# A change to a kernel

A Trainium2 kernel in Tile for eight cores. Each change is traced through the code before it is run; then its result is given, and at the end why.

## The inputs

From the reference program:

~~~python
D_MODEL = 1024
BATCH = 1
SEQ = 256
DEPTH = 2
N_A_LAYERS = DEPTH // 2
N_B_LAYERS = DEPTH - N_A_LAYERS
N_DENSE = (DEPTH + 1) // 2
N_MOE = DEPTH // 2
HEAD_DIM = 64
N_HEADS = D_MODEL // HEAD_DIM
LORA_DECAY = 64
LORA_ICLR = 64
LORA_VRES = 32
LORA_GATE = 160
GN_EPS = 64e-5
LN_EPS = 1e-5
MOBA_BLOCK = 256
MOBA_TOPK = 3
QUERY_CHUNK = 64
D_FF = 2816
N_EXPERTS = 8
TOP_K_EXPERTS = 2
D_FF_EXPERT = 3584
DEEPNORM_ALPHA = (2.0 * DEPTH) ** 0.25
DEEPNORM_BETA = (8.0 * DEPTH) ** -0.25
kernel_name = 'rwkv7_moba_yoco_deepnorm_moe'
~~~

The reference program's inputs, by name, type and shape, before any split over the cores:

~~~text
x: bfloat16 [1, 256, 1024]
rwkv_mu: bfloat16 [1, 6, 1024]
rwkv_w_rkv: bfloat16 [1, 3, 1024, 1024]
rwkv_w_out: bfloat16 [1, 1024, 1024]
rwkv_decay_w0: bfloat16 [1, 1024]
rwkv_decay_w1: bfloat16 [1, 1024, 64]
rwkv_decay_w2: bfloat16 [1, 64, 1024]
rwkv_iclr_a0: bfloat16 [1, 1024]
rwkv_iclr_a1: bfloat16 [1, 1024, 64]
rwkv_iclr_a2: bfloat16 [1, 64, 1024]
rwkv_vres_v0: bfloat16 [0, 1024]
rwkv_vres_v1: bfloat16 [0, 1024, 32]
rwkv_vres_v2: bfloat16 [0, 32, 1024]
rwkv_gate_g1: bfloat16 [1, 1024, 160]
rwkv_gate_g2: bfloat16 [1, 160, 1024]
rwkv_k_k: bfloat16 [1, 1024]
rwkv_k_a: bfloat16 [1, 1024]
rwkv_r_k: bfloat16 [1, 16, 64]
rwkv_gn_g: bfloat16 [1, 1024]
rwkv_gn_b: bfloat16 [1, 1024]
moba_w_k: bfloat16 [1024, 1024]
moba_w_v: bfloat16 [1024, 1024]
moba_w_q: bfloat16 [1, 1024, 1024]
moba_w_o: bfloat16 [1, 1024, 1024]
ffn_w_gate: bfloat16 [1, 1024, 2816]
ffn_w_up: bfloat16 [1, 1024, 2816]
ffn_w_down: bfloat16 [1, 2816, 1024]
moe_router: bfloat16 [1, 1024, 8]
moe_w_gate: bfloat16 [1, 8, 1024, 3584]
moe_w_up: bfloat16 [1, 8, 1024, 3584]
moe_w_down: bfloat16 [1, 8, 3584, 1024]
ln_g: bfloat16 [2, 2, 1024]
ln_b: bfloat16 [2, 2, 1024]
~~~

## The kernel

This version passes the check below. Parts that the changes do not touch are left out, as marked.

~~~python
import concourse.bass as bass
from concourse import mybir
BF = mybir.dt.bfloat16
F32 = mybir.dt.float32
A = mybir.AluOpType
AF = mybir.ActivationFunctionType
AX = mybir.AxisListType
GROUPS = [list(range(8))]
ALPHA = 4.0 ** 0.25
KAPPA = 0.6065306597126334 / 2.0
GN_EPS = 64e-5
# ... lines 12 to 18 stand in the diff
        "rwkv_w_out": (None, None, C8),
        "rwkv_decay_w0": (None, C8),
        "rwkv_decay_w2": (None, None, C8),
        "rwkv_iclr_a0": (None, C8),
        "rwkv_iclr_a2": (None, None, C8),
        "rwkv_gate_g2": (None, None, C8),
        "rwkv_k_k": (None, C8),
        "rwkv_k_a": (None, C8),
        "rwkv_r_k": (None, C8, None),
        "rwkv_gn_g": (None, C8),
        "rwkv_gn_b": (None, C8),
        "moba_w_k": (None, C8),
        "moba_w_v": (None, C8),
        "moba_w_q": (None, None, C8),
        "moba_w_o": (None, None, C8),
        "ffn_w_gate": (None, None, C8),
        "ffn_w_up": (None, None, C8),
        "ffn_w_down": (None, C8, None),
        "moe_w_gate": (None, C8, None, None),
        "moe_w_up": (None, C8, None, None),
        "moe_w_down": (None, C8, None, None),
    }
class Done(Exception):
    pass
def kernel(tc, ins, outs):
    try:
        _kernel(tc, ins, outs)
    except Done:
        pass
def _kernel(tc, ins, outs):
    nc = tc.nc
    V, S, G, T = nc.vector, nc.scalar, nc.gpsimd, nc.tensor
    out = outs[0]
    pid_sp = nc.sync.partition_id()
    pid_g = nc.gpsimd.partition_id()
    def dump(name, ap):
        if DBG == name:
            shp = ap.shape
            n = shp[-1]
# ... lines 58 to 64 stand in the diff
        def sb(shape, dtype=F32, pool=None, name=None):
            uid[0] += 1
            nm = f"{name or 't'}{uid[0]}"
            tag = name if name in BUFS else nm
            return (pool or cur[0]).tile(shape, dtype, name=nm, tag=tag, bufs=BUFS.get(name, 1))
        def psum(shape, dtype=F32):
            return psp.tile(shape, dtype, name="ps", tag="ps")
        ident = sb([128, 128], BF, pool=mp)
        G.memset(ident[:], 1.0)
        G.affine_select(ident[:], ident[:], [[1, 128]], A.is_equal, 0.0, base=0, channel_multiplier=-1)
        blk = sb([128, 128], BF, pool=mp)
        V.memset(blk[:], 0.0)
        V.memset(blk[0:64, 0:64], 1.0)
        V.memset(blk[64:128, 64:128], 1.0)
        cmat = sb([128, 128], BF)
        V.scalar_tensor_tensor(cmat[:], blk[:], -1.0 / 64, ident[:], A.mult, A.add)
        ones = sb([128, 128], BF, pool=mp)
        V.memset(ones[:], 1.0)
        mask_t = sb([128, 2, 256], BF)
        G.memset(mask_t[:], 1.0)
        for q in range(2):
            G.affine_select(mask_t[:, q, 0:128], mask_t[:, q, 0:128], [[1, 128]], A.is_gt, 0.0, base=0, channel_multiplier=-1)
            G.affine_select(mask_t[:, q, 128:256], mask_t[:, q, 128:256], [[1, 128]], A.is_ge, 0.0, base=0, channel_multiplier=-1)
        m32 = sb([128, 128], BF)
        V.memset(m32[:], 0.0)
        m64 = sb([128, 128], BF)
        V.memset(m64[:], 0.0)
        m128 = sb([128, 128], BF)
        V.memset(m128[:], 0.0)
        for q in range(4):
            V.memset(m32[32 * q:32 * q + 32, 32 * q:32 * q + 32], 1.0)
        m32u = sb([128, 128], BF)
        G.affine_select(m32u[:], m32[:], [[1, 128]], A.is_gt, 0.0, base=0, channel_multiplier=-1)
        m32l = sb([128, 128], BF)
        G.affine_select(m32l[:], m32[:], [[-1, 128]], A.is_gt, 0.0, base=0, channel_multiplier=1)
# ... lines 100 to 105 stand in the diff
        V.memset(epsg[:], GN_EPS)
        epsl = sb([128, 1], F32, pool=mp)
        V.memset(epsl[:], LN_EPS)
        onesf = sb([128, 256], F32)
        V.memset(onesf[:], 1.0)
        negm = sb([128, 128], BF, pool=mp)
        G.memset(negm[:], 0.0)
        G.affine_select(negm[:], negm[:], [[-1, 128]], A.is_ge, -1e30, base=0, channel_multiplier=1)
        vec = sb([128, 128], BF)
        V.memset(vec[96:128, :], 0.0)
        xin = sb([128, 2, 1024], BF)
        nc.sync.dma_start(out=xin[:, 0, :], in_=ins["x"][0, 0:128, :])
        nc.scalar.dma_start(out=xin[:, 1, :], in_=ins["x"][0, 128:256, :])
        nc.scalar.dma_start(out=vec[0:48, :], in_=ins["rwkv_mu"][0].rearrange("c (k p) -> (c k) p", p=128))
        nc.scalar.dma_start(out=vec[48:80, :], in_=ins["ln_g"].rearrange("l s (k p) -> (l s k) p", p=128))
        nc.scalar.dma_start(out=vec[80:112, :], in_=ins["ln_b"].rearrange("l s (k p) -> (l s k) p", p=128))
        for i, nm in enumerate(["rwkv_decay_w0", "rwkv_iclr_a0", "rwkv_k_k", "rwkv_k_a", "rwkv_r_k", "rwkv_gn_g", "rwkv_gn_b"]):
            src = ins[nm][:, :] if nm != "rwkv_r_k" else ins[nm].rearrange("a h n -> a (h n)")
            nc.gpsimd.dma_start(out=vec[112 + i:113 + i, :], in_=src)
        nc.sync.dma_start(out=vec[119:123, :], in_=ins["ln_g"][:, :, bass.ds(pid_sp * 128, 128)].rearrange("l s p -> (l s) p"))
        nc.sync.dma_start(out=vec[123:127, :], in_=ins["ln_b"][:, :, bass.ds(pid_sp * 128, 128)].rearrange("l s p -> (l s) p"))
        wl = sb([128, 8, 288], BF)
        nc.sync.dma_start(out=wl[:, :, 0:64], in_=ins["rwkv_decay_w1"][0].rearrange("(k p) f -> p k f", p=128))
        nc.sync.dma_start(out=wl[:, :, 64:128], in_=ins["rwkv_iclr_a1"][0].rearrange("(k p) f -> p k f", p=128))
        nc.sync.dma_start(out=wl[:, :, 128:288], in_=ins["rwkv_gate_g1"][0].rearrange("(k p) f -> p k f", p=128))
        wrkv = sb([128, 3, 8, 128], BF)
        for c in range(3):
            nc.sync.dma_start(out=wrkv[:, c], in_=ins["rwkv_w_rkv"][0, c].rearrange("(k p) f -> p k f", p=128))
        wa2 = sb([128, 128], BF)
        nc.sync.dma_start(out=wa2[0:64, :], in_=ins["rwkv_decay_w2"][0])
        nc.sync.dma_start(out=wa2[64:128, :], in_=ins["rwkv_iclr_a2"][0])
        g2 = sb([128, 2, 128], BF)
        nc.sync.dma_start(out=g2[:, 0, :], in_=ins["rwkv_gate_g2"][0, 0:128, :])
        nc.sync.dma_start(out=g2[0:32, 1, :], in_=ins["rwkv_gate_g2"][0, 128:160, :])
        wout = sb([128, 8, 128], BF, pool=mp)
        nc.sync.dma_start(out=wout[:], in_=ins["rwkv_w_out"][0].rearrange("(k p) f -> p k f", p=128))
        wfg = sb([128, 8, 352], BF, pool=mp)
        nc.sync.dma_start(out=wfg[:], in_=ins["ffn_w_gate"][0].rearrange("(k p) f -> p k f", p=128))
        wfu = sb([128, 8, 352], BF, pool=mp)
        nc.sync.dma_start(out=wfu[:], in_=ins["ffn_w_up"][0].rearrange("(k p) f -> p k f", p=128))
        wfd = sb([128, 3, 1024], BF, pool=mp)
        nc.sync.dma_start(out=wfd[:, 0:2, :], in_=ins["ffn_w_down"][0, 0:256, :].rearrange("(k p) f -> p k f", p=128))
        nc.sync.dma_start(out=wfd[0:96, 2, :], in_=ins["ffn_w_down"][0, 256:352, :])
        wqkv = sb([128, 3, 8, 128], BF, pool=mp)
        for c, nm in enumerate(["moba_w_q", "moba_w_k", "moba_w_v"]):
            src = ins[nm][0] if nm == "moba_w_q" else ins[nm][:, :]
            nc.sync.dma_start(out=wqkv[:, c], in_=src.rearrange("(k p) f -> p k f", p=128))
        wo = sb([128, 8, 128], BF, pool=mp)
        nc.sync.dma_start(out=wo[:], in_=ins["moba_w_o"][0].rearrange("(k p) f -> p k f", p=128))
# ... lines 155 to 160 stand in the diff
            pt = psum([128, 4, 256], BF)
            for k in range(4):
                for t in range(2):
                    kk = half * 4 + k
                    T.transpose(pt[:, k, t * 128:(t + 1) * 128], xin[:, t, kk * 128:(kk + 1) * 128], ident[:])
            if half == 0:
                V.tensor_copy(xT[:, 0:4, 2:258], pt[:])
            else:
                S.copy(xT[:, 4:8, 2:258], pt[:])
        pv = psum([128, 128], BF)
        T.transpose(pv[:], vec[:], ident[:])
        vt = sb([128, 128], F32, pool=mp)
        V.tensor_copy(vt[:], pv[:])
        vh = sb([128, 8], F32)
        V.tensor_scalar(vh[:, 0:4], vt[:, 112:116], 0.5, None, A.mult)
        V.tensor_scalar(vh[:, 4:5], vt[:, 115:116], -0.5, 1.0, A.mult, A.add)
        def col(i):
            return vt[:, i:i + 1]
        xo = sb([128, 256], BF, pool=mp)
        G.tensor_copy(xo[:], xT[:, bass.ds(pid_g, 1), 2:258])
        xx = sb([128, 8, 256], BF)
        V.tensor_tensor(xx[:, 0:4], xT[:, 0:4, 1:257], xT[:, 0:4, 2:258], A.subtract)
        V.tensor_tensor(xx[:, 4:8], xT[:, 4:8, 1:257], xT[:, 4:8, 2:258], A.subtract)
# ... lines 184 to 186 left out
        for c, (lo, hi) in enumerate([(0, 64), (64, 128), (128, 288)]):
            G.tensor_tensor(wlm[:, :, lo:hi], wl[:, :, lo:hi], mub[:, c, :].unsqueeze(2).broadcast_to([128, 8, hi - lo]), A.mult)
        xm = sb([128, 3, 8, 256], BF)
        for c in range(3):
            for k in range(8):
                V.scalar_tensor_tensor(xm[:, c, k], xx[:, k], col(c * 8 + k), xT[:, k, 2:258], A.mult, A.add)
        def lora(lo, m):
            p = psum([128, 256])
# ... lines 195 to 201 left out
        S.activation(hl[0:64, :], p1[0:64, :], AF.Tanh)
        V.tensor_copy(hl[64:128, :], p1[64:128, :])
        pzw = psum([128, 256])
        T.matmul(pzw[:], lhsT=wa2[0:64, :], rhs=hl[0:64, :], start=True, stop=True)
        pza = psum([128, 256])
        T.matmul(pza[:], lhsT=wa2[64:128, :], rhs=hl[64:128, :], start=True, stop=True)
        thw = sb([128, 256])
        S.activation(thw[:], pzw[:], AF.Tanh, bias=vh[:, 0:1], scale=0.5)
        tha = sb([128, 256])
        S.activation(tha[:], pza[:], AF.Tanh, bias=vh[:, 1:2], scale=0.5)
        pg0 = lora(128, 128)
        pg1 = lora(256, 32)
        hg = sb([128, 2, 256], BF)
        S.activation(hg[:, 0], pg0[:], AF.Tanh, scale=0.5)
        S.activation(hg[0:32, 1], pg1[0:32], AF.Tanh, scale=0.5)
        hg2 = sb([128, 2, 256], BF)
        V.tensor_scalar(hg2[:, 0], hg[:, 0], 0.5, 0.5, A.mult, A.add)
        V.tensor_scalar(hg2[0:32, 1], hg[0:32, 1], 0.5, 0.5, A.mult, A.add)
        pg = psum([128, 256])
        T.matmul(pg[:], lhsT=g2[:, 0], rhs=hg2[:, 0], start=True, stop=False)
        T.matmul(pg[:], lhsT=g2[0:32, 1], rhs=hg2[0:32, 1], start=False, stop=True)
        gT = sb([128, 256])
        S.copy(gT[:], pg[:])
        cs = sb([128, 260])
        V.memset(cs[:, 0:1], 0.0)
        V.tensor_tensor_scan(cs[:, 1:257], thw[:], onesf[:], 0.0, A.add, A.add)
        cb = sb([128, 8])
        cmid = cs[:, 0:256].rearrange("p (c i) -> p c i", c=2)[:, :, 64]
# ... lines 230 to 236 stand in the diff
            S.activation(ea[:, c, 0:129], cs[:, 128 * c:128 * c + 129], AF.Exp, bias=cb[:, c:c + 1], scale=-KAPPA)
            S.activation(en[:, c], cs[:, 128 * c + 1:128 * c + 129], AF.Exp, bias=cb[:, 2 + c:3 + c], scale=KAPPA)
        ff = sb([128, 1])
        S.activation(ff[:], cb[:, 4:5], AF.Exp, scale=KAPPA)
        def proj(c):
            p = psum([128, 256])
            for k in range(8):
                T.matmul(p[:], lhsT=wrkv[:, c, k], rhs=xm[:, c, k], start=(k == 0), stop=(k == 7))
            return p
        pr, pk, pvv = proj(0), proj(1), proj(2)
        v3 = lambda ap: ap.rearrange("p (c i) -> p c i", c=2)
        sq = sb([128, 256], BF)
        S.activation(sq[:], pk[:], AF.Square, scale=col(114))
        pss = psum([128, 256])
        T.matmul(pss[:], lhsT=blk[:], rhs=sq[:], start=True, stop=True)
        ss = sb([128, 256])
        V.tensor_scalar(ss[:], pss[:], 1e-24, None, A.max)
        lnk = sb([128, 256])
        S.activation(lnk[:], ss[:], AF.Ln)
        rn = sb([128, 256])
        S.activation(rn[:], lnk[:], AF.Exp, scale=-0.5)
        kkn = sb([128, 256])
        V.scalar_tensor_tensor(kkn[:], pk[:], col(114), rn[:], A.mult, A.mult)
# ... lines 260 to 263 left out
        V.tensor_scalar(aa[:], tha[:], 0.5, 0.5, A.mult, A.add)
# ... lines 265 to 269 left out
        V.tensor_scalar(tk[:], tha[:], vh[:, 3:4], vh[:, 4:5], A.mult, A.add)
# ... lines 271 to 276 left out
        V.scalar_tensor_tensor(rkb[:], pr[:], col(116), k2[:], A.mult, A.mult)
        vT = sb([128, 256], BF)
        S.copy(vT[:], pvv[:])
        ptv = psum([128, 2, 128], BF)
        for t in range(2):
            T.transpose(ptv[:, t], vT[:, t * 128:(t + 1) * 128], ident[:])
        Vt = sb([128, 2, 128], BF)
        S.copy(Vt[:], ptv[:])
        psb = psum([128, 256])
# ... lines 286 to 288 left out
        V.tensor_scalar(bon[:], bon[:], col(118), None, A.add)
        D = sb([128, 4, 128], BF)
        M1 = sb([128, 4, 128], BF)
        M2 = sb([128, 4, 128], BF)
        DT = sb([128, 4, 128], BF)
        bc4 = lambda m, n: m[:].unsqueeze(1).broadcast_to([128, n, 128])
        AbT = sb([128, 2, 3, 256], BF)
        AkT = sb([128, 2, 3, 256], BF)
        for h in range(2):
            hp = slice(64 * h, 64 * h + 64)
            pl = psum([128, 2, 128])
            for c in range(2):
                T.matmul(pl[:, c], lhsT=AR[hp, c, 0], rhs=BK[hp, 0, c], start=True, stop=True)
            V.tensor_tensor(D[:, 2 * h:2 * h + 2], pl[:], bc4(m32l, 2), A.mult)
            V.tensor_tensor(M1[:, 2 * h:2 * h + 2], pl[:], bc4(m64, 2), A.mult)
            V.tensor_tensor(M2[:, 2 * h:2 * h + 2], pl[:], bc4(m128, 2), A.mult)
            for c in range(2):
                pa = psum([128, 2, 256])
                arf = AR[hp, c].rearrange("p q i -> p (q i)")
                T.matmul(pa[:, 0], lhsT=BK[hp, 0, c], rhs=arf, start=True, stop=True)
                T.matmul(pa[:, 1], lhsT=BK[hp, 1, c], rhs=arf, start=True, stop=True)
                V.tensor_tensor(DT[:, 2 * h + c], pa[:, 0, 0:128], m32u[:], A.mult)
                V.tensor_tensor(AbT[:, h, c], pa[:, 0], mask_t[:, 0], A.mult)
                V.tensor_tensor(AkT[:, h, c], pa[:, 1], mask_t[:, 0], A.mult)
            pa = psum([128, 2, 256])
            arf = AR[hp, 1].rearrange("p q i -> p (q i)")
            T.matmul(pa[:, 0], lhsT=BKf[hp, 0], rhs=arf, start=True, stop=True)
            T.matmul(pa[:, 1], lhsT=BKf[hp, 1], rhs=arf, start=True, stop=True)
            S.copy(AbT[:, h, 2], pa[:, 0])
            S.copy(AkT[:, h, 2], pa[:, 1])
        P, PT = D, DT
        X = sb([128, 4, 128], BF)
        V.tensor_tensor(X[:], DT[:], bc4(ident, 4), A.add)
        for lev in range(4):
            pp = psum([128, 4, 128])
            for m in range(4):
                T.matmul(pp[:, m], lhsT=PT[:, m], rhs=P[:, m], start=True, stop=True)
            Pn = sb([128, 4, 128], BF)
            V.tensor_copy(Pn[:], pp[:])
            if lev < 3:
                pq = psum([128, 4, 128])
                for m in range(4):
                    T.matmul(pq[:, m], lhsT=P[:, m], rhs=PT[:, m], start=True, stop=True)
                PTn = sb([128, 4, 128], BF)
                S.copy(PTn[:], pq[:])
                PT = PTn
            P = Pn
            px = psum([128, 4, 128])
            for m in range(4):
                T.matmul(px[:, m], lhsT=ident[:], rhs=X[:, m], start=True, stop=False)
                T.matmul(px[:, m], lhsT=P[:, m], rhs=X[:, m], start=False, stop=True)
            Xn = sb([128, 4, 128], BF)
            S.copy(Xn[:], px[:])
            X = Xn
        for M in (M1, M2):
            pq = psum([128, 4, 128])
            for m in range(4):
                T.matmul(pq[:, m], lhsT=M[:, m], rhs=X[:, m], start=True, stop=True)
            Q = sb([128, 4, 128], BF)
            V.tensor_copy(Q[:], pq[:])
            ptt = psum([128, 4, 128], BF)
            for m in range(4):
                T.transpose(ptt[:, m], X[:, m], ident[:])
            TT = sb([128, 4, 128], BF)
            S.copy(TT[:], ptt[:])
            px = psum([128, 4, 128])
            for m in range(4):
                T.matmul(px[:, m], lhsT=ident[:], rhs=X[:, m], start=True, stop=False)
                T.matmul(px[:, m], lhsT=TT[:, m], rhs=Q[:, m], start=False, stop=True)
            Xn = sb([128, 4, 128], BF)
            S.copy(Xn[:, 0:2], px[:, 0:2])
            V.tensor_copy(Xn[:, 2:4], px[:, 2:4])
            X = Xn
        U = sb([128, 2, 128], BF)
        for c in range(2):
            pr_ = psum([128, 128])
            for h in range(2):
                hv = slice(64 * h, 64 * h + 64)
                if c == 0:
                    T.matmul(pr_[:, hv], lhsT=AkT[:, h, 0, 0:128], rhs=Vt[:, 0, hv], start=True, stop=True)
                else:
                    T.matmul(pr_[:, hv], lhsT=AkT[:, h, 1, 0:128], rhs=Vt[:, 1, hv], start=True, stop=False)
                    T.matmul(pr_[:, hv], lhsT=AkT[:, h, 2, 0:128], rhs=Vt[:, 0, hv], start=False, stop=False)
                    T.matmul(pr_[:, hv], lhsT=AbT[:, h, 2, 0:128], rhs=U[:, 0, hv], start=False, stop=True)
            Rr = sb([128, 128], BF)
            V.tensor_copy(Rr[:], pr_[:])
            pu = psum([128, 128])
            for h in range(2):
                hv = slice(64 * h, 64 * h + 64)
                T.matmul(pu[:, hv], lhsT=X[:, 2 * h + c], rhs=Rr[:, hv], start=True, stop=True)
            V.tensor_copy(U[:, c], pu[:])
        py = psum([128, 256])
        for h in range(2):
            hv = slice(64 * h, 64 * h + 64)
# ... lines 383 to 386 left out
            T.matmul(py[hv, 128:256], lhsT=Vt[:, 1, hv], rhs=AkT[:, h, 1, 128:256], start=False, stop=False)
            T.matmul(py[hv, 128:256], lhsT=U[:, 1, hv], rhs=AbT[:, h, 1, 128:256], start=False, stop=True)
        ysb = sb([128, 256], BF)
        S.copy(ysb[:], py[:])
        dump("yraw", ysb[:])
        pyc = psum([128, 256])
        T.matmul(pyc[:], lhsT=cmat[:], rhs=ysb[:], start=True, stop=True)
        ysq = sb([128, 256], BF)
        S.activation(ysq[:], pyc[:], AF.Square)
        pvar = psum([128, 256])
        T.matmul(pvar[:], lhsT=blk[:], rhs=ysq[:], start=True, stop=True)
        lv = sb([128, 256])
        S.activation(lv[:], pvar[:], AF.Ln, bias=epsg[:], scale=1.0 / 64)
        rs = sb([128, 256])
        S.activation(rs[:], lv[:], AF.Exp, scale=-0.5)
        yn = sb([128, 256])
        V.tensor_tensor(yn[:], pyc[:], rs[:], A.mult)
        V.scalar_tensor_tensor(yn[:], yn[:], col(117), bon[:], A.mult, A.add)
        yf = sb([128, 256], BF, pool=mp)
# ... lines 406 to 414 stand in the diff
                inc = cc.remote_dma_broadcast_einops(dst[:], src[:], remote_sem=recv, repeat="R P F -> S P R F")
                cc.wait_inc(recv, inc, acquire=[dst[:]])
            return dst
        def alltoall(src, name):
            dst = sb([128, 8, 256], BF, name=name)
            with tc.collective(replica_groups=GROUPS, shared_outs=[dst[:]], sems=1) as cc:
                (recv,) = cc.sems
# ... lines 422 to 463 stand in the diff
            for k in range(8):
                T.matmul(p[:], lhsT=w[:, k], rhs=src[:, k], start=(k == 0), stop=(k == 7))
            return p
        def residual(ho, p):
# ... lines 468 to 489 stand in the diff
            for f in range(3):
                m = fw[f]
                T.matmul(pd[:], lhsT=wfd[0:m, f, d * 128:(d + 1) * 128], rhs=act[0:m, f], start=(f == 0), stop=(f == 2))
            if d % 2 == 0:
# ... lines 494 to 529 stand in the diff
            pe = sb([128, 384], BF)
            sm = sb([128, 2])
            S.activation(pe[:, 0:128], pS[:, 0:128], AF.Exp, bias=nm[:, 0:1], accum_out=sm[:, 0:1])
            S.activation(pe[:, 128:384], pS[:, 128:384], AF.Exp, bias=nm[:, 1:2], accum_out=sm[:, 1:2])
            rc = sb([128, 2])
# ... lines 535 to 611 stand in the diff
                T.transpose(pt[:, k], h4T[:, k, t * 128:(t + 1) * 128], ident[:])
            if t == 0:
                V.tensor_copy(ob4[:, t], pt[:].rearrange("p k c -> p (k c)"))
            else:
                S.copy(ob4[:, t], pt[:].rearrange("p k c -> p (k c)"))
            nc.sync.dma_start(out=out[0, t * 128:(t + 1) * 128, :], in_=ob4[:, t])
~~~

## The check

Each version is built for the chip and then run in the instruction-level simulator with its race detector on. The run must end, and the outputs must be finite and agree with the reference within bounds. A version can fail by a data race, a semaphore race, a deadlock, NaN or inf, wrong values, a read of memory that it has not written, or a refusal by the build. The simulator fills memory that was never written with NaN and refuses most reads of bytes that still belong to an earlier tile. Tile gives a tile its slot at its first write; tiles of one tag take their slots in the order in which the code first writes them, while other ready work may be reordered; a deadlock over slots is found when the kernel is built.

## Change 1, to the kernel above

~~~diff
--- before.py
+++ after.py
@@ -12,7 +12,10 @@
 LN_EPS = 1e-5
 C8 = ("core_a", "core_b", "hbm")
 DBG = None
-BUFS = {"za": 1, "zs": 1, "zc": 1, "hT": 2, "part": 1, "rcv": 1, "ga": 1}
+BUFS = {"za": 1, "zc": 1, "hT": 1, "part": 1, "ga": 1, "P": 1, "PG": 1, "xs": 1, "PGT": 1, "ys": 1, "yt": 1, "th": 2, "sg": 2, "h3k": 1}
+CAP = 96
+N1, N2 = 20, 10
+SYNC = mybir.DependencyInfo(mybir.DependencyClass.Sync, mybir.DependencyReason.DATA)
 def input_shard_spec():
     return {
         "rwkv_w_rkv": (None, None, None, C8),
@@ -58,7 +61,7 @@
             nc.gpsimd.dma_start(out=out[0, 0:shp[0], 0:n], in_=ap)
             raise Done()
     from contextlib import ExitStack
-    with tc.sbuf_pool(name="main", bufs=1) as mp, tc.psum_pool(name="ps", bufs=8) as psp, ExitStack() as late:
+    with tc.sbuf_pool(name="main", bufs=1) as mp, tc.sbuf_pool(name="moe1", bufs=1) as moe1, tc.psum_pool(name="ps", bufs=8) as psp, ExitStack() as late:
         uid = [0]
         early = ExitStack()
         cur = [early.enter_context(tc.sbuf_pool(name="rwkv", bufs=1))]
@@ -100,6 +103,12 @@
         V.memset(m64[32:64, 0:32], 1.0)
         V.memset(m64[96:128, 64:96], 1.0)
         V.memset(m128[64:128, 0:64], 1.0)
+        tri = sb([128, 128], BF, pool=mp)
+        V.tensor_copy(tri[:], mask_t[:, 0, 0:128])
+        iota_i = sb([128, 3 * CAP], mybir.dt.int32)
+        G.iota(iota_i[:], pattern=[[1, 3 * CAP]], base=0, channel_multiplier=0)
+        iota = sb([128, 3 * CAP], F32, pool=mp)
+        G.tensor_copy(iota[:], iota_i[:])
         zero1 = sb([128, 1], F32, pool=mp)
         V.memset(zero1[:], 0.0)
         epsg = sb([128, 1], F32, pool=mp)
@@ -155,6 +164,29 @@
         rtr = sb([128, 8, 9], BF, pool=mp)
         nc.sync.dma_start(out=rtr[:, :, 0:8], in_=ins["moe_router"][0].rearrange("(k p) f -> p k f", p=128))
         nc.sync.dma_start(out=rtr[:, :, 8:9], in_=ins["moe_router"][0, :, bass.ds(pid_sp, 1)].rearrange("(k p) f -> p k f", p=128))
+        chunks = []
+        pools = {}
+        def load_chunk(i, pool=None):
+            pool = pool or moe1
+            tag, bufs = ("w1", N1) if pool is moe1 else ("w2", N2)
+            uid[0] += 1
+            if i < 28:
+                w = pool.tile([128, 8, 256], BF, name=f"w{uid[0]}", tag=tag, bufs=bufs)
+                c = (i // 2) * 256
+                src = ins["moe_w_gate" if i % 2 == 0 else "moe_w_up"][0, 0, :, c:c + 256].rearrange("(k p) f -> p k f", p=128)
+            else:
+                w = pool.tile([128, 2, 1024], BF, name=f"w{uid[0]}", tag=tag, bufs=bufs)
+                c = (i - 28) * 256
+                src = ins["moe_w_down"][0, 0, c:c + 256, :].rearrange("(k p) f -> p k f", p=128)
+            return w, nc.sync.dma_start(out=w[:], in_=src)
+        def load_chunks(n, after=None):
+            for _ in range(n):
+                i = len(chunks)
+                w, dma = load_chunk(i, moe2 if N1 <= i < N1 + N2 else None)
+                chunks.append(w)
+                if after is not None:
+                    tc.add_manual_dep(dma.ins, after.ins.name, SYNC, reason="pace")
+        load_chunks(N1)
         xT = sb([128, 8, 258], BF)
         V.memset(xT[:, :, 0:2], 0.0)
         for half in range(2):
@@ -230,7 +262,6 @@
         V.tensor_scalar(cb[:, 0:2], cmid, KAPPA, None, A.mult)
         V.tensor_scalar(cb[:, 2:4], cmid, -KAPPA, None, A.mult)
         V.tensor_tensor(cb[:, 4:5], cs[:, 64:65], cs[:, 192:193], A.subtract)
-        S.preload_act_table_set("natural_log_exp_and_others")
         ea = sb([128, 2, 132])
         en = sb([128, 2, 128])
         for c in range(2):
@@ -406,9 +437,9 @@
         V.tensor_tensor(yf[:], yn[:], gT[:], A.mult)
         dump("yf", yf[:])
         early.close()
+        moe2 = late.enter_context(tc.sbuf_pool(name="moe2", bufs=1, reuse_waits="tile"))
         cur[0] = late.enter_context(tc.sbuf_pool(name="late", bufs=1, reuse_waits="tile"))
-        moep = cur[0]
-        def allgather(src, name):
+        def broadcast(src, name):
             dst = sb([128, 8, 256], BF, name=name)
             with tc.collective(replica_groups=GROUPS, shared_outs=[dst[:]], sems=1) as cc:
                 (recv,) = cc.sems
@@ -422,42 +453,65 @@
                 inc = cc.remote_dma_broadcast_einops(dst[:], src[:], remote_sem=recv, rearrange="R P S F -> S P R F")
                 cc.wait_inc(recv, inc, acquire=[dst[:]])
             return dst
-        def ln_exchange(z, idx, need_own=True):
+        def exchange_z(z):
             zb = sb([128, 256], BF)
             V.tensor_copy(zb[:], z[:])
-            za = allgather(zb, "za")
-            psm = psum([128, 256])
-            for k in range(8):
-                T.matmul(psm[:], lhsT=ones[:], rhs=za[:, k], start=(k == 0), stop=(k == 7))
-            zs = sb([128, 8, 256], BF, name="zs")
-            S.activation(zs[:, 0:3], za[:, 0:3], AF.Square)
-            V.tensor_tensor(zs[:, 3:8], za[:, 3:8], za[:, 3:8], A.mult)
-            psq = psum([128, 256])
-            for k in range(8):
-                T.matmul(psq[:], lhsT=ones[:], rhs=zs[:, k], start=(k == 0), stop=(k == 7))
-            mean = sb([128, 256], BF)
-            S.mul(mean[:], psm[:], 1.0 / 1024)
-            m2 = sb([128, 256])
-            S.activation(m2[:], psm[:], AF.Square, scale=1.0 / 1024)
-            var = sb([128, 256])
-            V.scalar_tensor_tensor(var[:], psq[:], 1.0 / 1024, m2[:], A.mult, A.subtract)
-            S.activation(var[:], var[:], AF.Ln, bias=epsl[:])
-            rstd = sb([128, 256], BF)
-            S.activation(rstd[:], var[:], AF.Exp, scale=-0.5)
+            sq = sb([128, 256], BF)
+            S.activation(sq[:], z[:], AF.Square)
+            za = sb([128, 8, 256], BF, name="za")
+            pst = psum([128, 4])
+            for t in range(2):
+                T.matmul(pst[:, t:t + 1], lhsT=zb[:, t * 128:(t + 1) * 128], rhs=ones[:, 0:1], start=True, stop=True)
+            for t in range(2):
+                T.matmul(pst[:, 2 + t:3 + t], lhsT=sq[:, t * 128:(t + 1) * 128], rhs=ones[:, 0:1], start=True, stop=True)
+            st = sb([128, 4])
+            V.tensor_copy(st[:], pst[:])
+            sta = sb([128, 8, 4])
+            with tc.collective(replica_groups=GROUPS, shared_outs=[za[:], sta[:]], sems=2) as cc:
+                r1, r2 = cc.sems
+                i1 = cc.remote_dma_broadcast_einops(za[:], zb[:], remote_sem=r1, repeat="R P F -> S P R F")
+                i2 = cc.remote_dma_broadcast_einops(sta[:], st[:], remote_sem=r2, repeat="R P F -> S P R F")
+                cc.wait_inc(r1, i1, acquire=[za[:]])
+                cc.wait_inc(r2, i2, acquire=[sta[:]])
+            red = sb([128, 4])
+            V.tensor_reduce(red[:], sta[:].rearrange("p s q -> p q s"), AX.X, A.add)
+            mm = sb([128, 4])
+            V.tensor_scalar(mm[:], red[:], 1.0 / 1024, None, A.mult)
+            m2 = sb([128, 2])
+            V.tensor_tensor(m2[:], mm[:, 0:2], mm[:, 0:2], A.mult)
+            var = sb([128, 2])
+            V.tensor_tensor(var[:], mm[:, 2:4], m2[:], A.subtract)
+            rn = sb([128, 4])
+            G.tensor_scalar(rn[:, 0:2], var[:], LN_EPS, -0.5, A.add, A.pow)
+            V.scalar_tensor_tensor(rn[:, 2:4], mm[:, 0:2], -1.0, rn[:, 0:2], A.mult, A.mult)
+            return za, rn
+        def layer_norm(z, idx):
+            za, rn = exchange_z(z)
+            return layer_norm_apply(za, rn, z, idx)
+        def layer_norm_apply(za, rn, z, idx):
+            rnb = sb([128, 4], BF)
+            V.tensor_copy(rnb[:], rn[:])
+            pb = psum([128, 2, 256])
+            for q in range(2):
+                for t in range(2):
+                    T.matmul(pb[:, q, t * 128:(t + 1) * 128], lhsT=rnb[:, 2 * q + t:2 * q + t + 1].broadcast_to([128, 128]), rhs=ident[:], start=True, stop=True)
+            rb = sb([128, 2, 256], BF)
+            V.tensor_copy(rb[:, 0], pb[:, 0])
+            S.copy(rb[:, 1], pb[:, 1])
             hT = sb([128, 8, 256], BF, name="hT")
             zc = sb([128, 8, 256], BF, name="zc")
-            for q in range(2):
-                ks = slice(4 * q, 4 * q + 4)
-                V.tensor_tensor(zc[:, ks], za[:, ks], mean[:].unsqueeze(1).broadcast_to([128, 4, 256]), A.subtract)
-                V.tensor_tensor(zc[:, ks], zc[:, ks], rstd[:].unsqueeze(1).broadcast_to([128, 4, 256]), A.mult)
-                for k in range(4 * q, 4 * q + 4):
-                    V.tensor_scalar(hT[:, k], zc[:, k], col(48 + idx * 8 + k), col(80 + idx * 8 + k), A.mult, A.add)
-            ho = None
-            if need_own:
-                ho = sb([128, 256])
-                V.tensor_tensor(ho[:], z[:], mean[:], A.subtract)
-                V.tensor_tensor(ho[:], ho[:], rstd[:], A.mult)
-                V.tensor_scalar(ho[:], ho[:], col(119 + idx), col(123 + idx), A.mult, A.add)
+            for q in range(4):
+                ks = slice(2 * q, 2 * q + 2)
+                V.tensor_tensor(zc[:, ks], za[:, ks], rb[:, 0].unsqueeze(1).broadcast_to([128, 2, 256]), A.mult)
+                V.tensor_tensor(zc[:, ks], zc[:, ks], rb[:, 1].unsqueeze(1).broadcast_to([128, 2, 256]), A.add)
+                for k in range(2 * q, 2 * q + 2):
+                    S.activation(hT[:, k], zc[:, k], AF.Identity, bias=col(80 + idx * 8 + k), scale=col(48 + idx * 8 + k))
+            if z is None:
+                return hT, None
+            ho = sb([128, 256])
+            G.tensor_tensor(ho[:], z[:], rb[:, 0], A.mult)
+            G.tensor_tensor(ho[:], ho[:], rb[:, 1], A.add)
+            G.tensor_scalar(ho[:], ho[:], col(119 + idx), col(123 + idx), A.mult, A.add)
             return hT, ho
         def own_proj(w, src):
             p = psum([128, 256])
@@ -468,22 +522,32 @@
             z = sb([128, 256])
             V.scalar_tensor_tensor(z[:], ho[:], ALPHA, p[:], A.mult, A.add)
             return z
-        ya = allgather(yf, "ga")
+        def silu_mul(dst, g, u, shape):
+            th = sb(shape, name="th")
+            S.activation(th[:], g, AF.Tanh, scale=0.5)
+            sg = sb(shape, name="sg")
+            V.scalar_tensor_tensor(sg[:], th[:], 1.0, g, A.add, A.mult)
+            V.scalar_tensor_tensor(dst, sg[:], 0.5, u, A.mult, A.mult)
+        ya = broadcast(yf, "ga")
         z1 = residual(xo, own_proj(wout, ya))
-        h1T, h1o = ln_exchange(z1, 0)
+        h1T, h1o = layer_norm(z1, 0)
         dump("h1", h1T[:, 0])
         fw = [128, 128, 96]
         act = sb([128, 3, 256], BF)
-        S.preload_act_table_set("silu_and_others")
+        pf = [psum([128, 2, 256]) for f in range(3)]
+        for k in range(8):
+            for f in range(3):
+                for q, w in enumerate((wfg, wfu)):
+                    last = T.matmul(pf[f][0:fw[f], q], lhsT=w[:, k, f * 128:f * 128 + fw[f]], rhs=h1T[:, k], start=(k == 0), stop=(k == 7))
+            if k == 0:
+                load_chunks(5, after=last)
         for f in range(3):
             m = fw[f]
-            pgu = psum([128, 2, 256])
-            for q, w in enumerate((wfg, wfu)):
-                for k in range(8):
-                    T.matmul(pgu[0:m, q], lhsT=w[:, k, f * 128:f * 128 + m], rhs=h1T[:, k], start=(k == 0), stop=(k == 7))
+            th = sb([128, 256])
+            S.activation(th[0:m], pf[f][0:m, 0], AF.Tanh, scale=0.5)
             sg = sb([128, 256])
-            S.activation(sg[0:m], pgu[0:m, 0], AF.Silu)
-            V.tensor_tensor(act[0:m, f], sg[0:m], pgu[0:m, 1], A.mult)
+            V.scalar_tensor_tensor(sg[0:m], th[0:m], 1.0, pf[f][0:m, 0], A.add, A.mult)
+            V.scalar_tensor_tensor(act[0:m, f], sg[0:m], 0.5, pf[f][0:m, 1], A.mult, A.mult)
         part = sb([128, 8, 256], BF, name="part")
         for d in range(8):
             pd = psum([128, 256])
@@ -494,36 +558,41 @@
                 V.tensor_copy(part[:, d], pd[:])
             else:
                 S.copy(part[:, d], pd[:])
-        S.preload_act_table_set("natural_log_exp_and_others")
-        def reduce8(part, name):
-            rcv = alltoall(part, name)
+        def reduce8(part):
+            rcv = alltoall(part, "ga")
             p = psum([128, 256])
             for r in range(8):
                 T.matmul(p[:], lhsT=ident[:], rhs=rcv[:, r], start=(r == 0), stop=(r == 7))
             return p
-        z2 = residual(h1o, reduce8(part, "rcv"))
-        h2T, h2o = ln_exchange(z2, 1)
+        z2 = residual(h1o, reduce8(part))
+        h2T, h2o = layer_norm(z2, 1)
         dump("h2", h2T[:, 0])
-        pq_ = own_proj(wqkv[:, 0], h2T)
+        pq_, pk_, pv_ = psum([128, 256]), psum([128, 256]), psum([128, 2, 128])
+        for k in range(8):
+            T.matmul(pq_[:], lhsT=wqkv[:, 0, k], rhs=h2T[:, k], start=(k == 0), stop=(k == 7))
+            last = T.matmul(pk_[:], lhsT=wqkv[:, 1, k], rhs=h2T[:, k], start=(k == 0), stop=(k == 7))
+            if k == 0:
+                load_chunks(5, after=last)
+        for t in range(2):
+            for k in range(8):
+                T.matmul(pv_[:, t], lhsT=h2T[:, k, t * 128:(t + 1) * 128], rhs=wqkv[:, 2, k], start=(k == 0), stop=(k == 7))
         qT = sb([128, 256], BF)
         S.mul(qT[:], pq_[:], 0.125)
-        pk_ = own_proj(wqkv[:, 1], h2T)
         kT = sb([128, 256], BF)
         V.tensor_copy(kT[:], pk_[:])
-        pv_ = psum([128, 2, 128])
-        for t in range(2):
-            for k in range(8):
-                T.matmul(pv_[:, t], lhsT=h2T[:, k, t * 128:(t + 1) * 128], rhs=wqkv[:, 2, k], start=(k == 0), stop=(k == 7))
         Va = sb([128, 2, 128], BF)
         S.copy(Va[:], pv_[:])
         po = psum([128, 256])
-        for h in range(2):
-            hp = slice(64 * h, 64 * h + 64)
+        HP = [slice(0, 64), slice(64, 128)]
+        pSs, pes, pTs = [], [], []
+        for hp in HP:
             pS = psum([128, 384])
             T.matmul(pS[:, 0:128], lhsT=qT[hp, 0:128], rhs=kT[hp, 0:128], start=True, stop=False)
             T.matmul(pS[:, 0:128], lhsT=ident[:], rhs=negm[:], start=False, stop=True)
             T.matmul(pS[:, 128:384], lhsT=qT[hp, 128:256], rhs=kT[hp, :], start=True, stop=False)
             T.matmul(pS[:, 256:384], lhsT=ident[:], rhs=negm[:], start=False, stop=True)
+            pSs.append(pS)
+        for pS in pSs:
             nm = sb([128, 2])
             V.tensor_reduce(nm[:, 0:1], pS[:, 0:128], AX.X, A.max, negate=True)
             V.tensor_reduce(nm[:, 1:2], pS[:, 128:384], AX.X, A.max, negate=True)
@@ -535,77 +604,136 @@
             V.reciprocal(rc[:], sm[:])
             V.tensor_scalar(pe[:, 0:128], pe[:, 0:128], rc[:, 0:1], None, A.mult)
             V.tensor_scalar(pe[:, 128:384], pe[:, 128:384], rc[:, 1:2], None, A.mult)
+            pes.append(pe)
+        for pe in pes:
             ptp = psum([128, 384], BF)
             for b in range(3):
                 T.transpose(ptp[:, b * 128:(b + 1) * 128], pe[:, b * 128:(b + 1) * 128], ident[:])
             pT = sb([128, 384], BF)
             V.tensor_copy(pT[:], ptp[:])
+            pTs.append(pT)
+        for hp, pT in zip(HP, pTs):
             T.matmul(po[hp, 0:128], lhsT=Va[:, 0, hp], rhs=pT[:, 0:128], start=True, stop=True)
             T.matmul(po[hp, 128:256], lhsT=Va[:, 0, hp], rhs=pT[:, 128:256], start=True, stop=False)
             T.matmul(po[hp, 128:256], lhsT=Va[:, 1, hp], rhs=pT[:, 256:384], start=False, stop=True)
         ob = sb([128, 256], BF)
         S.copy(ob[:], po[:])
-        oa = allgather(ob, "ga")
+        oa = broadcast(ob, "ga")
         z3 = residual(h2o, own_proj(wo, oa))
-        h3T, h3o = ln_exchange(z3, 2)
+        h3T, h3o = layer_norm(z3, 2)
         dump("h3", h3T[:, 0])
         pl = psum([128, 2, 16])
         for t in range(2):
             for k in range(8):
                 T.matmul(pl[:, t, 0:9], lhsT=h3T[:, k, t * 128:(t + 1) * 128], rhs=rtr[:, k], start=(k == 0), stop=(k == 7))
+        h3k = sb([128, 2, 1024], BF, name="h3k")
+        for t in range(2):
+            pt = psum([128, 8, 128], BF)
+            for k in range(8):
+                T.transpose(pt[:, k], h3T[:, k, t * 128:(t + 1) * 128], ident[:])
+            S.copy(h3k[:, t], pt[:].rearrange("p k c -> p (k c)"))
         lg = sb([128, 2, 16])
         V.tensor_copy(lg[:, :, 0:9], pl[:, :, 0:9])
         top = sb([128, 2, 8])
         for t in range(2):
             V.max(top[:, t], lg[:, t, 0:8])
+        ssel = sb([128, 2, 1], BF)
+        V.tensor_tensor(ssel[:], lg[:, :, 8:9], top[:, :, 1:2], A.is_ge)
+        ppos = psum([128, 4])
+        T.matmul(ppos[:, 0:1], lhsT=tri[:], rhs=ssel[:, 0], start=True, stop=True)
+        T.matmul(ppos[:, 1:2], lhsT=ones[:], rhs=ssel[:, 0], start=True, stop=False)
+        T.matmul(ppos[:, 1:2], lhsT=tri[:], rhs=ssel[:, 1], start=False, stop=True)
+        T.matmul(ppos[:, 2:3], lhsT=ones[:], rhs=ssel[:, 0], start=True, stop=False)
+        T.matmul(ppos[:, 2:3], lhsT=ones[:], rhs=ssel[:, 1], start=False, stop=True)
+        pos = sb([128, 4])
+        V.tensor_copy(pos[:, 0:3], ppos[:, 0:3])
+        cnt = sb([128, 1], mybir.dt.int32)
+        V.tensor_copy(cnt[:], pos[:, 2:3])
         ex = sb([128, 2, 2])
         V.tensor_tensor(ex[:, :, 0:1], lg[:, :, 8:9], top[:, :, 0:1], A.subtract)
         V.tensor_tensor(ex[:, :, 1:2], top[:, :, 1:2], top[:, :, 0:1], A.subtract)
-        sel = sb([128, 2, 1])
-        V.tensor_tensor(sel[:], lg[:, :, 8:9], top[:, :, 1:2], A.is_ge)
         S.activation(ex[:], ex[:], AF.Exp)
         den = sb([128, 2, 1])
         V.tensor_scalar(den[:], ex[:, :, 1:2], 1.0, None, A.add)
         V.reciprocal(den[:], den[:])
-        V.tensor_tensor(sel[:], sel[:], ex[:, :, 0:1], A.mult)
-        gate = sb([128, 2, 1], BF)
-        V.tensor_tensor(gate[:], sel[:], den[:], A.mult)
-        pgb = psum([128, 256])
-        for t in range(2):
-            T.matmul(pgb[:, t * 128:(t + 1) * 128], lhsT=gate[:, t].broadcast_to([128, 128]), rhs=ident[:], start=True, stop=True)
-        gbc = sb([128, 256])
-        V.tensor_copy(gbc[:], pgb[:])
-        dump("gate", gbc[:])
-        S.preload_act_table_set("silu_and_others")
-        actm = sb([128, 28, 256], BF)
-        WG = [None] * 28
-        for f in range(28):
-            if f % 4 == 0:
-                wg = moep.tile([128, 8, 512], BF, name="wg", tag="wg", bufs=2)
-                wu = moep.tile([128, 8, 512], BF, name="wu", tag="wu", bufs=2)
-                nc.sync.dma_start(out=wg[:], in_=ins["moe_w_gate"][0, 0, :, f * 128:f * 128 + 512].rearrange("(k p) f -> p k f", p=128))
-                nc.sync.dma_start(out=wu[:], in_=ins["moe_w_up"][0, 0, :, f * 128:f * 128 + 512].rearrange("(k p) f -> p k f", p=128))
-            j = (f % 4) * 128
-            pgu = psum([128, 2, 256])
-            for q, w in enumerate((wg, wu)):
-                for k in range(8):
-                    T.matmul(pgu[:, q], lhsT=w[:, k, j:j + 128], rhs=h3T[:, k], start=(k == 0), stop=(k == 7))
-            sg = moep.tile([128, 256], F32, name="sg", tag="sg", bufs=3)
-            S.activation(sg[:], pgu[:, 0], AF.Silu)
-            V.tensor_tensor(actm[:, f], sg[:], pgu[:, 1], A.mult)
-        S.preload_act_table_set("natural_log_exp_and_others")
-        wd = moep.tile([128, 28, 1024], BF, name="wd", tag="wd", bufs=1)
-        for f in range(0, 28, 4):
-            nc.sync.dma_start(out=wd[:, f:f + 4], in_=ins["moe_w_down"][0, 0, f * 128:f * 128 + 512, :].rearrange("(k p) f -> p k f", p=128))
+        gate = sb([128, 2, 1])
+        V.tensor_tensor(gate[:], ex[:, :, 0:1], den[:], A.mult)
+        sself = sb([128, 2, 1])
+        V.tensor_copy(sself[:], ssel[:])
+        V.tensor_tensor(gate[:], sself[:], gate[:], A.mult)
         part2 = sb([128, 8, 256], BF, name="part")
-        for d in range(8):
-            pd = psum([128, 256])
-            for f in range(28):
-                T.matmul(pd[:], lhsT=wd[:, f, d * 128:(d + 1) * 128], rhs=actm[:, f], start=(f == 0), stop=(f == 27))
-            V.tensor_tensor(part2[:, d], pd[:], gbc[:], A.mult)
-        z4 = residual(h3o, reduce8(part2, "rcv"))
-        h4T, _ = ln_exchange(z4, 3, need_own=False)
-        ob4 = sb([128, 2, 1024], BF)
+        actm = sb([128, 28, CAP], BF)
+        def moe_pass(off, get_gu, get_d, first):
+            P = sb([128, 2, CAP], BF, name="P")
+            PG = sb([128, 2, CAP], BF, name="PG")
+            for t in range(2):
+                V.tensor_scalar(P[:, t], iota[:, off:off + CAP], pos[:, t:t + 1], sself[:, t], A.is_equal, A.mult)
+            pxs = [psum([128, 4, CAP]) for _ in range(2)]
+            xs = sb([128, 8, CAP], BF, name="xs")
+            for hf in range(2):
+                for d in range(4):
+                    for t in range(2):
+                        kk = hf * 4 + d
+                        T.matmul(pxs[hf][:, d], lhsT=h3k[:, t, kk * 128:(kk + 1) * 128], rhs=P[:, t], start=(t == 0), stop=(t == 1))
+                if hf == 0:
+                    V.tensor_copy(xs[:, 0:4], pxs[0][:])
+                else:
+                    S.copy(xs[:, 4:8], pxs[1][:])
+            for t in range(2):
+                V.tensor_scalar(PG[:, t], iota[:, off:off + CAP], pos[:, t:t + 1], gate[:, t], A.is_equal, A.mult)
+            for fp in range(14):
+                wg, wu = get_gu(fp)
+                pgu = psum([128, 2, 2, CAP])
+                for j in range(2):
+                    for q, w in enumerate((wg, wu)):
+                        for k in range(8):
+                            T.matmul(pgu[:, q, j], lhsT=w[:, k, j * 128:(j + 1) * 128], rhs=xs[:, k], start=(k == 0), stop=(k == 7))
+                silu_mul(actm[:, 2 * fp:2 * fp + 2], pgu[:, 0], pgu[:, 1], [128, 2, CAP])
+            ppg = psum([128, 2, 128], BF)
+            for t in range(2):
+                T.transpose(ppg[0:CAP, t], PG[:, t], ident[:])
+            PGT = sb([128, 256], BF, name="PGT")
+            V.tensor_copy(PGT[0:CAP], ppg[0:CAP].rearrange("p t c -> p (t c)"))
+            py_ = [psum([128, 4, CAP]) for _ in range(2)]
+            for fp in range(14):
+                wd = get_d(fp)
+                for j in range(2):
+                    f = 2 * fp + j
+                    for d in range(8):
+                        T.matmul(py_[d // 4][:, d % 4], lhsT=wd[:, j, d * 128:(d + 1) * 128], rhs=actm[:, f], start=(f == 0), stop=(f == 27))
+            ys = sb([128, 8, CAP], BF, name="ys")
+            V.tensor_copy(ys[:, 0:4], py_[0][:])
+            S.copy(ys[:, 4:8], py_[1][:])
+            pyt = psum([128, 8, 128], BF)
+            for d in range(8):
+                T.transpose(pyt[0:CAP, d], ys[:, d], ident[:])
+            yt = sb([128, 8, 128], BF, name="yt")
+            V.tensor_copy(yt[0:CAP, 0:4], pyt[0:CAP, 0:4])
+            S.copy(yt[0:CAP, 4:8], pyt[0:CAP, 4:8])
+            for d in range(4):
+                pd = psum([128, 2, 256])
+                for e in range(2):
+                    T.matmul(pd[:, e], lhsT=yt[0:CAP, 2 * d + e], rhs=PGT[0:CAP], start=True, stop=True)
+                dst = part2[:, 2 * d:2 * d + 2]
+                if not first:
+                    V.tensor_tensor(dst, pd[:], dst, A.add)
+                elif d % 2 == 0:
+                    V.tensor_copy(dst, pd[:])
+                else:
+                    S.copy(dst, pd[:])
+        load_chunks(42 - len(chunks))
+        moe_pass(0, lambda fp: (chunks[2 * fp], chunks[2 * fp + 1]), lambda fp: chunks[28 + fp], True)
+        n = nc.values_load(cnt[0:1, 0:1], min_val=0, max_val=256)
+        with tc.If(n > CAP):
+            for off in (CAP, 2 * CAP):
+                def gu(fp):
+                    return load_chunk(2 * fp)[0], load_chunk(2 * fp + 1)[0]
+                moe_pass(off, gu, lambda fp: load_chunk(28 + fp)[0], False)
+        z4 = residual(h3o, reduce8(part2))
+        za4, rn4 = exchange_z(z4)
+        dump("z4", z4[:])
+        h4T, _ = layer_norm_apply(za4, rn4, None, 3)
+        ob4 = sb([128, 2, 1024], BF, name="h3k")
         for t in range(2):
             pt = psum([128, 8, 128], BF)
             for k in range(8):
~~~

### Trace

1. The hunks, in order.
 - `BUFS`: drops `zs` and `rcv`, sets `hT` to 1, adds `P, PG, xs, PGT, ys, yt, th, sg, h3k`; adds `CAP = 96`, `N1, N2 = 20, 10`.
 - Pool `moe1`; constants `tri`, `iota` in `mp`.
 - `load_chunk(s)`: 42 weight chunks of 4096 bytes per partition, tags `w1` (20) and `w2` (10), DMAs on `nc.sync`.
 - Activation-table preloads removed.
 - Pool `moe2`; `allgather` renamed `broadcast`.
 - `exchange_z`: two broadcasts, two semaphores; `layer_norm_apply`.
 - Dense FFN: three banks `pf[f]`, loop order k, f, q.
 - Attention: q, k, v projections and head loops regrouped.
 - Router: prefix positions `ppos`, gates, `h3k`.
 - `moe_pass`: gather by `P`, expert, scatter by `PGT`; repeated under `tc.If(n > CAP)`; `ob4` takes tag `h3k`.

2. Chunk slots. `load_chunks(N1)` fills `w1` with chunks 0 to 19. Two calls of `load_chunks(5, after=last)` put chunks 20 to 29 in `w2`. `load_chunks(42 - len(chunks))` puts 30 to 41 in `w1` again. Can chunk 30 wait for ever for chunk 0? Chunk 0 is read only by `get_gu(0)`, which needs `xs` and no late chunk. Its release follows the fp=0 matmuls. Chunk 41 takes the slot of chunk 11, last read at fp=5. The down loop reads 28 and 29 in `w2`, then 30 onward. No cycle appears.

3. The `If` body. Per pass it loads 42 chunks into `w1`, each consumed before slots run out: two per fp, then one per fp. Tiles of 20 slots turn over with reads in the same order. Offsets 96 and 192 read `iota` up to column 288, its width. `cnt` is the total from two `ones` matmuls, at most 256, covered by three passes. It closes.

4. `exchange_z`. `pst` gets four one-matmul groups in one bank, each `start=True, stop=True`. A later start clears bits but not data (the Trainium skill, PSUM page), and nothing accumulates afterwards, so all four columns survive. `za` and `sta` are written by separate broadcasts, `r1` and `r2`, each with its own `wait_inc` and `acquire`, so neither increment can fill the other wait. The reads of `sta` by `tensor_reduce` and `za` by `zc` follow. `rn[:, 0:2]` is (var + eps)^-0.5 and `rn[:, 2:4]` is -mean times that. The operands of GpSimd here are SBUF tiles. It closes.

5. `layer_norm_apply`. `pb` is [128,2,256] fp32, one bank, four closed groups. `rb` holds scale and shift; `zc = za*rb0 + rb1`; the Identity activation applies gain and bias columns. `h4T` passes `z=None` and skips `ho`. No unwritten byte is read.

6. Dense FFN. `pf = [psum([128, 2, 256]) for f in range(3)]`: 512 fp32 per partition, 2048 bytes, so both q halves share one bank. The order is `for k`, `for f`, `for q`, with `start=(k == 0)`. Do two open groups meet in one bank and quadrant? For f=0:
 - k=0, q=0: start clears the bank's bits, writes columns 0 to 255, sets their bits.
 - k=0, q=1: start clears the whole bank's bits again, including those of columns 0 to 255; writes 256 to 511.
 - k=1, q=0: `start=False`, bits clear, so it overwrites the k=0 gate product.
 - k=1, q=1: bits set, so it adds.
 - k=4 and k=7 add to both halves.
 The gate half therefore ends as the sum over k=1 to 7, and one eighth of its contraction is lost; the up half is whole. The same happens for f=1 and f=2 (96 partitions, three quadrants, all cleared). PE keeps matmuls in program order, so no schedule repairs it. No NaN follows, because the overwrite is finite.

7. The former code ran all k for q=0 and only then q=1, so its second start met a finished group. The change of loop order is what leaves the groups open together.

8. Attention. `pq_`, `pk_`, `pv_` are separate tiles, hence separate banks, so the interleaved k loop over `pq_` and `pk_` is sound. `pv_` runs t by t, closed in turn. In `pS`, group 0:128 closes before group 128:384 starts, and 256:384 adds with bits set. `po` keeps its sequential order. This closes.

9. Router. `ppos` columns 0, 1, 2 run as consecutive complete groups. `tri` copies the strict mask, so `pos` is the count of earlier selected tokens. `pos[:, 0:3]` is written before its reads; column 3 is not read. `PG` uses `gate`, masked by `sself`.

10. `moe_pass` accumulators. `pxs` and `pgu` close each group before the next start. `py_ = [psum([128, 4, CAP])...]` is 384 fp32, 1536 bytes, one bank for four d values. The loop is fp, j, then d, with `start=(f == 0)`. At f=0, d=0, 1, 2, 3 each clear the bank, leaving only d=3 with set bits. At f=1, d=0, 1, 2 overwrite, d=3 adds. At f=27 the sums for d=0, 1, 2 and 4, 5, 6 lack f=0, 128 of 3584 hidden units. This is the fault of step 6 a second time.

11. Remaining reads. `yt[0:CAP]` and `PGT[0:CAP]` are written on exactly the 96 partitions read. `part2` is written whole in the first pass and only added to under the `If`. `pd` is one bank with two closed groups. `ob4` reuses the `h3k` slot after the last `P` matmul of the block.

12. Space. Main about 31 KiB, `moe1` 80, `moe2` 40, named late tags and `actm` about 38.5, unnamed late tiles about 28.6: about 218 KiB if every unnamed tag keeps its own bytes for the pool's life. The Trainium skill's SBUF page gives about 208 KiB usable. Whether the late pool reserves every such tag at once is not settled by the printed lines. A refusal is a real possibility.

13. Weighing. The lost first terms in `pf` and `py_` are certain on every schedule. They feed `act`, `z2` and all later stages, and stay finite. Space is the rival that would come earlier, but it rests on allocator behaviour not printed. The forecast is a completed run with values outside the bounds, the dense gate losing its k=0 block first.

Verdict before the run: it gives wrong values (chance of passing: 8 in 100).

### Result

The version was refused by the build.

~~~text
AssertionError: tensor_scalar on nc.gpsimd: op0=add and op1=pow must each be one of bypass, add, subtract, mult, max, min, is_equal, is_gt, is_ge, is_le, is_lt, the Pool engine's TENSOR_SCALAR op set (neuron-cc: NCC_IXCG966 "Instruction engine check failed (Pool)"; a bit-vector op pair is a Vector-engine-only form there, NCC_IBIR766). not_equal and the bit-vector ops run on nc.vector.tensor_scalar; divide, pow, mod and abs_max on neither engine's tensor_scalar
~~~

## Trying a fix

The build refuses `G.tensor_scalar(rn[:, 0:2], var[:], LN_EPS, -0.5, A.add, A.pow)`, a line that the change added in `exchange_z`: op0=add is in Pool's printed set, op1=pow is not, and the message bars pow from the Vector form too. No other printed line uses pow. The repair must supply (var + eps)^-0.5 otherwise; Ln with bias `epsl`, then Exp at scale -0.5, is the removed `ln_exchange` formula. That refusal also hides the faults of steps 6 and 10: a later start clears the bits of groups still open in its bank. With these loops and a start for each group, `pf` needs six groups and `py_` eight in separate banks. Separate tiles fit the eight PSUM slots and keep the k-outer and f-outer loops, whereas reordering would undo them.

~~~diff
--- before.py
+++ after.py
@@ -483,5 +483,6 @@
             V.tensor_tensor(var[:], mm[:, 2:4], m2[:], A.subtract)
             rn = sb([128, 4])
-            G.tensor_scalar(rn[:, 0:2], var[:], LN_EPS, -0.5, A.add, A.pow)
+            S.activation(var[:], var[:], AF.Ln, bias=epsl[:])
+            S.activation(rn[:, 0:2], var[:], AF.Exp, scale=-0.5)
             V.scalar_tensor_tensor(rn[:, 2:4], mm[:, 0:2], -1.0, rn[:, 0:2], A.mult, A.mult)
             return za, rn
@@ -535,9 +536,9 @@
         fw = [128, 128, 96]
         act = sb([128, 3, 256], BF)
-        pf = [psum([128, 2, 256]) for f in range(3)]
+        pf = [[psum([128, 256]) for q in range(2)] for f in range(3)]
         for k in range(8):
             for f in range(3):
                 for q, w in enumerate((wfg, wfu)):
-                    last = T.matmul(pf[f][0:fw[f], q], lhsT=w[:, k, f * 128:f * 128 + fw[f]], rhs=h1T[:, k], start=(k == 0), stop=(k == 7))
+                    last = T.matmul(pf[f][q][0:fw[f]], lhsT=w[:, k, f * 128:f * 128 + fw[f]], rhs=h1T[:, k], start=(k == 0), stop=(k == 7))
             if k == 0:
                 load_chunks(5, after=last)
@@ -545,8 +546,8 @@
             m = fw[f]
             th = sb([128, 256])
-            S.activation(th[0:m], pf[f][0:m, 0], AF.Tanh, scale=0.5)
+            S.activation(th[0:m], pf[f][0][0:m], AF.Tanh, scale=0.5)
             sg = sb([128, 256])
-            V.scalar_tensor_tensor(sg[0:m], th[0:m], 1.0, pf[f][0:m, 0], A.add, A.mult)
-            V.scalar_tensor_tensor(act[0:m, f], sg[0:m], 0.5, pf[f][0:m, 1], A.mult, A.mult)
+            V.scalar_tensor_tensor(sg[0:m], th[0:m], 1.0, pf[f][0][0:m], A.add, A.mult)
+            V.scalar_tensor_tensor(act[0:m, f], sg[0:m], 0.5, pf[f][1][0:m], A.mult, A.mult)
         part = sb([128, 8, 256], BF, name="part")
         for d in range(8):
@@ -695,5 +696,5 @@
             PGT = sb([128, 256], BF, name="PGT")
             V.tensor_copy(PGT[0:CAP], ppg[0:CAP].rearrange("p t c -> p (t c)"))
-            py_ = [psum([128, 4, CAP]) for _ in range(2)]
+            py_ = [psum([128, CAP]) for _ in range(8)]
             for fp in range(14):
                 wd = get_d(fp)
@@ -701,8 +702,9 @@
                     f = 2 * fp + j
                     for d in range(8):
-                        T.matmul(py_[d // 4][:, d % 4], lhsT=wd[:, j, d * 128:(d + 1) * 128], rhs=actm[:, f], start=(f == 0), stop=(f == 27))
+                        T.matmul(py_[d][:], lhsT=wd[:, j, d * 128:(d + 1) * 128], rhs=actm[:, f], start=(f == 0), stop=(f == 27))
             ys = sb([128, 8, CAP], BF, name="ys")
-            V.tensor_copy(ys[:, 0:4], py_[0][:])
-            S.copy(ys[:, 4:8], py_[1][:])
+            for d in range(4):
+                V.tensor_copy(ys[:, d], py_[d][:])
+                S.copy(ys[:, 4 + d], py_[4 + d][:])
             pyt = psum([128, 8, 128], BF)
             for d in range(8):
~~~

Ln and Exp replace the refused op by forms that the passing kernel used, and no two open groups share a bank any longer. Eight `py_` tiles fill the eight slots, but every earlier holder can finish without them and `pyt` needs only their evacuation, so no cycle over slots is seen. The space total of step 12 stays the chief risk, followed by whatever the refusal hid in the `If` body or the pacing edges. The weights favour neither outcome strongly. Chance of passing: 55 in 100.

The patched version was refused by the build.

~~~text
ValueError: Not enough space for pool "rwkv" with 99.875 kb per partition, max_allocated=0 in MemoryType.SB. There was 96.71875 kb per partition left
Pool allocated at kernel.py:67
~~~

### A second try, on top of the first

The pow refusal is gone; it hid a space fault, and the PSUM patch is untested. Pool "rwkv" needs 99.875 kb per partition and 96.71875 was left, 3.15625 short. `moe1`, opened before it, holds 20 chunks of 4 KiB, so N1 = 20 sets it off. N1 = 19 frees 4 KiB; chunks 19 to 28 then fill `moe2`. The same slip likely waits after `early.close()`: the printed tags of `late` sum to about 68 KiB, beside 40 in `moe2`, against about 100.7. Unnamed tiles never share a slot, so `z`, `ho`, `sq` and `rb` cost once per layer norm (`ho` not in the last), and the FFN's `th` and `sg` once per f. Shared tags for these dead tiles save 14.5 KiB, and cost no prefetch; cutting N2 would.

~~~diff
--- before.py
+++ after.py
@@ -13,7 +13,7 @@
 C8 = ("core_a", "core_b", "hbm")
 DBG = None
-BUFS = {"za": 1, "zc": 1, "hT": 1, "part": 1, "ga": 1, "P": 1, "PG": 1, "xs": 1, "PGT": 1, "ys": 1, "yt": 1, "th": 2, "sg": 2, "h3k": 1}
+BUFS = {"za": 1, "zc": 1, "hT": 1, "part": 1, "ga": 1, "P": 1, "PG": 1, "xs": 1, "PGT": 1, "ys": 1, "yt": 1, "th": 2, "sg": 2, "h3k": 1, "zres": 1, "hown": 1, "zsq": 1, "rb": 1}
 CAP = 96
-N1, N2 = 20, 10
+N1, N2 = 19, 10
 SYNC = mybir.DependencyInfo(mybir.DependencyClass.Sync, mybir.DependencyReason.DATA)
 def input_shard_spec():
@@ -457,5 +457,5 @@
             zb = sb([128, 256], BF)
             V.tensor_copy(zb[:], z[:])
-            sq = sb([128, 256], BF)
+            sq = sb([128, 256], BF, name="zsq")
             S.activation(sq[:], z[:], AF.Square)
             za = sb([128, 8, 256], BF, name="za")
@@ -497,5 +497,5 @@
                 for t in range(2):
                     T.matmul(pb[:, q, t * 128:(t + 1) * 128], lhsT=rnb[:, 2 * q + t:2 * q + t + 1].broadcast_to([128, 128]), rhs=ident[:], start=True, stop=True)
-            rb = sb([128, 2, 256], BF)
+            rb = sb([128, 2, 256], BF, name="rb")
             V.tensor_copy(rb[:, 0], pb[:, 0])
             S.copy(rb[:, 1], pb[:, 1])
@@ -510,5 +510,5 @@
             if z is None:
                 return hT, None
-            ho = sb([128, 256])
+            ho = sb([128, 256], name="hown")
             G.tensor_tensor(ho[:], z[:], rb[:, 0], A.mult)
             G.tensor_tensor(ho[:], ho[:], rb[:, 1], A.add)
@@ -521,5 +521,5 @@
             return p
         def residual(ho, p):
-            z = sb([128, 256])
+            z = sb([128, 256], name="zres")
             V.scalar_tensor_tensor(z[:], ho[:], ALPHA, p[:], A.mult, A.add)
             return z
@@ -545,7 +545,7 @@
         for f in range(3):
             m = fw[f]
-            th = sb([128, 256])
+            th = sb([128, 256], name="th")
             S.activation(th[0:m], pf[f][0][0:m], AF.Tanh, scale=0.5)
-            sg = sb([128, 256])
+            sg = sb([128, 256], name="sg")
             V.scalar_tensor_tensor(sg[0:m], th[0:m], 1.0, pf[f][0][0:m], A.add, A.mult)
             V.scalar_tensor_tensor(act[0:m, f], sg[0:m], 0.5, pf[f][1][0:m], A.mult, A.mult)
~~~

With 19 slots `rwkv` has about 100.7 KiB for its 99.875, and `moe2` with `late` comes to about 93.5. Each shared tile is dead before its tag's next first write: `z1` is last read by `h1o`, and `h1o` by `z2`. Chunks 29 to 41 take the slots of chunks 0 to 12, whose readers need no later chunk. The risks are padding, the slot waits of the `If` body, and the PSUM patch and collectives, which no run has tested yet. Chance of passing: 57 in 100.

The patched version passed the check.

The patched version passed the check but was not run on a chip. The patch cures the fault: the power is computed by allowed ScalarE functions, and `rwkv` fits. No run tested alone the shared tags, or the separate banks of `pf` and `py_`, so neither is proven needed. Given up are the `pow` form, the change's departure from Ln and Exp in layer norm, and one chunk of preload: 29 are held, not 30.

## Why change 1 failed

The message gives the rule that decides the first refusal: both operations of a `tensor_scalar` on `nc.gpsimd` have to be in the Pool engine's set. `layer_norm(z1, 0)` is the first caller of `exchange_z`. Before the change `ln_exchange` formed the same quantity on ScalarE, with `AF.Ln` and then `AF.Exp`, so it needed no `pow` on GpSimd.

The second refusal has its own rule: a pool's size is reserved beside every pool still open, so the pools alive together have to fit one partition. The Trainium skill's SBUF page gives about 208 KiB usable per partition. Before the change the expert weights lay in the `late` pool, opened only after `early.close()`, and so were never counted beside `rwkv`. The new `moe1` is open through both.

On a chip. The build refuses this version, so no program exists and nothing reaches a chip.

The trace in hindsight. Step 4 went wrong. It gave the meaning of `rn[:, 0:2]`, wrote "The operands of GpSimd here are SBUF tiles. It closes", and never asked whether GpSimd's `tensor_scalar` has `A.pow`, though the printed line names engine, form and both operations.

Step 12 was right to call a refusal over space a real possibility, but it added `moe2` and `late` to `moe1` and never weighed `rwkv`, the pool that the second message refused. Its total for the late pools was not tested, since the last try cut those as well. Step 13 ranked wrong values above any refusal.

Steps 6, 7 and 10 describe a further fault, which the PSUM page supports: open groups sharing a bank in `pf` and `py_`. Their recount holds: 128 of 1024 terms lost for the gate half, 128 of 3584 for six of the eight `d`. No run reached the simulator with it: the build refused change 1, and the first try already gave each group its own bank.

To carry over. When a change adds a `tensor_scalar` on `nc.gpsimd`, check each of its two operations against the op set that the message lists, besides where its operands lie; `pow` is outside it. When it adds a pool, sum it with every pool open at the same time.
